# A change to a kernel

A Trainium2 kernel in raw Bass. Each change is traced through the code before it is run; then its result is given, and at the end why.

## The inputs

From the reference program:

~~~python
D_MODEL = 1024
BATCH = 1
SEQ = 256
DEPTH = 1
A_HEADS = 8
A_HEAD_DIM = 64
A_WIDTH = A_HEADS * A_HEAD_DIM
IDX_HEADS = 4
IDX_DIM = 64
TOPK_MAX = 256
B_HEADS = 8
B_NOPE_DIM = 64
B_ROPE_DIM = 32
B_QK_DIM = B_NOPE_DIM + B_ROPE_DIM
B_V_DIM = 64
B_WIDTH = B_HEADS * B_V_DIM
Q_LORA = 256
KV_LORA = 128
ROPE_THETA = 10000.0
REL_BUCKETS = 32
REL_MAX_DIST = 128
N_BRANCHES = 2
D_FF = 4 * D_MODEL
Q_BLOCK = 128
EPS = 1e-6
NEG_INF = -1e30
IN_SIZES = (A_WIDTH, A_HEAD_DIM, A_HEAD_DIM, IDX_HEADS * IDX_DIM, IDX_DIM, IDX_HEADS,
            Q_LORA, KV_LORA, B_ROPE_DIM, N_BRANCHES * D_MODEL)
D_IN = sum(IN_SIZES)
DEPTH_2 = 2
N_MIXERS = 2
N_HEADS = 16
HEAD_DIM = 64
ATTN_WIDTH = N_HEADS * HEAD_DIM
A_KV_HEADS = 2
A_WINDOW = 128
B_KV_HEADS = 2
CMP_BLOCK = 32
CMP_STRIDE = 16
CMP_HIDDEN = 256
SEL_BLOCK = 64
SEL_TOPK = 16
SEL_LOCAL = 2
B_WINDOW = 512
REL_MAX_DIST_2 = 1024
D_FF_2 = -(-(8 * D_MODEL) // (3 * 256)) * 256
BLOCK_Q = 128
SEL_QCHUNK = 64
RMS_EPS = 1e-6
def setup_inputs(seed=0):
    out = dict(first_inputs(seed))
    for name, value in second_inputs(seed + 1).items():
        if name != "x":
            out[name + "_2"] = value
    return out
def setup_inputs(seed=0):
    import zlib
    import numpy as np
    out = dict(_drawn_inputs(seed))
    spreads = {}
    factors = {'b_gate': 8.0,
     'q_latent_norm_g': 8.0,
     'kv_latent_norm_g': 8.0,
     'mlp_norm_g': 3.018,
     'attn_norm_2': 3.616,
     'a_b_qkv_2': 4.778,
     'a_sinks_2': 4.181,
     'b_cmp_pos_2': 4.162}
    for name, (base, spread) in spreads.items():
        noise = np.random.default_rng([zlib.crc32(name.encode()), seed]).standard_normal(out[name].shape)
        drawn = base * np.exp(spread * noise) if base else spread * noise
        out[name] = jnp.asarray(drawn.astype(out[name].dtype))
    for name, factor in factors.items():
        out[name] = (out[name] * factor).astype(out[name].dtype)
    return out
~~~

## The kernel

This version passes the check below. Parts that the changes do not touch are left out, as marked.

~~~python
import numpy as np
T = 256
D = 1024
LOG_STARTS = [16, 19, 21, 24, 27, 31, 35, 40, 46, 52, 59, 67, 77, 87, 99, 113]
LOG_STARTS_2 = [16, 21, 27, 35, 46, 59, 77, 99, 128, 166, 216, 280, 363]
HI_SLOTS = 8
ST_PAIRS = 6
STAG = 4
FIRST_FILL = ([("uq", 1)] + [("g", i) for i in range(2, 7)] + [("aq", 0), ("aq", 1), ("g", 7), ("aq", 2), ("g", 8), ("aq", 3)]
              + [("g", i) for i in range(9, 16)])
def _schedule():
    s = [("akik", 0, 1024), ("iq", 0, 1024), ("iq", 1, 1024), ("avw", 0, 544), ("ckv", 0, 1024), ("cq", 0, 1024), ("cq", 1, 1024)]
    s += [("g", 0, 1024), ("kr", 0, 768), ("g", 1, 1024), ("ukv", 0, 1024), ("uq", 0, 1024)]
    s += [(name, i, 1024) for name, i in FIRST_FILL]
    s += [("ab", i, 1024) for i in range(8)]
    s += [("w_out", i, 1024) for i in range(8)]
    s += _mlp_order("ff", 32)
    s += [("swa_k", 0, 1024), ("swa_v", 0, 1024)] + [("swa_q", i, 1024) for i in range(8)]
    s += [("swa_o", i, 1024) for i in range(8)]
    s += _mlp_order("gu0", 22)
    s += [("nsa_kv", 0, 1024), ("nsa_kv", 1, 1024)]
    s += [("cw1", i, 1024) for i in range(8)]
# ... lines 23 to 27 left out
def _mlp_order(kind, n):
    s = []
    ups = ["ff1"] if kind == "ff" else ["gate", "up"]
    for f in range(n):
        s += [(kind + "_" + u, f, 1024) for u in ups]
        if 2 <= f and f - 2 < n - STAG:
            s += [(kind + "_down", f - 2, 1024)]
    return s + [(kind + "_down", f, 1024) for f in range(n - STAG, n)]
# ... lines 36 to 56 left out
        first = n if n < 16 else 15 + sum(n >= x for x in LOG_STARTS)
# ... lines 58 to 66 left out
    def tile(m):
        k, n = m.shape
        return m.reshape(k // 128, 128, n).transpose(1, 0, 2).reshape(128, -1)
    def cols(m, a, n=128):
        return tile(m[:, a:a + n])
# ... lines 72 to 137 left out
    def __init__(self, sem):
        self.sem, self.ops, self.count, self.seen = sem, [], 0, {}
    def wait(self, marks):
        if marks is None:
            return
        if isinstance(marks, list):
            for m in marks:
                self.wait(m)
            return
        sem, value = marks
        if self.seen.get(sem.name, 0) < value:
            self.seen[sem.name] = value
            self.ops.append(lambda e: e.wait_ge(sem, value))
    def do(self, f, *marks):
        self.wait(list(marks))
        self.ops.append(f)
    def mark(self, f, *marks):
        self.wait(list(marks))
        sem = self.sem
        self.ops.append(lambda e: f(e).then_inc(sem, 1))
        self.count += 1
        return (sem, self.count)
    def run(self, e):
        for op in self.ops:
            op(e)
class Port:
    def __init__(self, sem):
        self.sem, self.value = sem, 0
    def send(self, lane, out, src, *marks):
        lane.wait(list(marks))
        sem = self.sem
        lane.ops.append(lambda e: e.dma_start(out, src).then_inc(sem, 16))
        self.value += 16
        return (sem, self.value)
def _program(nc, io, sched):
# ... lines 173 to 175 left out
    ACT, ALU, AX = mybir.ActivationFunctionType, mybir.AluOpType, mybir.AxisListType
    pe = Lane(nc.alloc_semaphore("pe"))
    act = Lane(nc.alloc_semaphore("act"))
    dve = Lane(nc.alloc_semaphore("dve"))
    pool = Lane(nc.alloc_semaphore("pool"))
    sp = Lane(nc.alloc_semaphore("sp"))
    def port(name):
        return Port(nc.alloc_semaphore(name))
# ... lines 184 to 190 left out
    def at(name, shape, dt, offset):
        return nc.alloc_sbuf_tensor_at(name, shape, dt, offset=offset)
    def work(name, shape, dt, offset):
        return at(name, shape, dt, WK0 + offset)
# ... lines 195 to 197 left out
    XT = at("XT", [128, 8, 256], F32, X0)
    HTH = at("HTH", [128, 8, 256], F32R, HT0)
    HTL = at("HTL", [128, 8, 256], F32R, HT0 + 8192)
    OTH = at("OTH", [128, 8, 256], F32R, OT0)
    OTL = at("OTL", [128, 8, 256], F32R, OT0 + 8192)
    idc = at("idc", [128, 512], F32, CS0)
    col = at("col", [128, 128], F32, CS0 + 2048)
# ... lines 205 to 207 left out
    RR = at("RR", [128, 4, 256], F32, CS0 + 3840)
# ... lines 209 to 216 left out
    SQ = work("SQ", [128, 8, 256], F32, 0)
    causal = idc[:, 128:512]
    def gain(i, k):
        return col[:, 8 * i + k:8 * i + k + 1]
    invf, sgn, late, epsc, quarter, eps2 = (col[:, c:c + 1] for c in (101, 102, 103, 104, 121, 122))
    nought = col[:, 123:125]
    bank = [nc.alloc_psum_tensor(f"bank{i}", [128, 512], F32) for i in range(8)]
    free = [[] for _ in range(8)]
    def mm(out, l, r, start, stop, *marks):
        pe.do(lambda e: e.matmul(out, l, r, start=start, stop=stop), *marks)
    def mm_end(out, l, r, start, *marks):
        return pe.mark(lambda e: e.matmul(out, l, r, start=start, stop=True), *marks)
    def turn(out, src, n, *marks):
        return pe.mark(lambda e: e.transpose(out, src, idc[0:n, 0:n]), *marks)
    def fn(out, src, func, *marks, bias=None, scale=1.0, accum=None):
        def go(e):
            if bias is None and accum is None:
                return e.activation(out, src, func, scale=scale)
            if bias is None:
                return e.activation(out, src, func, scale=scale, accum_out=accum)
            if accum is None:
                return e.activation(out, src, func, bias=bias, scale=scale)
            return e.activation(out, src, func, bias=bias, scale=scale, accum_out=accum)
        return act.mark(go, *marks)
    def cp(out, src, *marks, scale=1.0):
        return fn(out, src, ACT.Copy, *marks, scale=scale)
    def tt(lane, out, a, b, op, *marks):
        return lane.mark(lambda e: e.tensor_tensor(out, a, b, op), *marks)
    def ts(lane, out, a, s1, op1, *marks, s2=None, op2=None):
        if op2 is None:
            return lane.mark(lambda e: e.tensor_scalar(out, a, s1, None, op1), *marks)
        return lane.mark(lambda e: e.tensor_scalar(out, a, s1, s2, op1, op2), *marks)
    def stt(out, a, s, b, op1, op2, *marks):
        return dve.mark(lambda e: e.scalar_tensor_tensor(out, a, s, b, op1, op2), *marks)
    def top(out, a, b, least, *marks):
        return dve.mark(lambda e: e.tensor_tensor_reduce(out, a, b, -1.0, 3.0e38, ALU.add, ALU.min, least), *marks)
    def recip(out, a, *marks):
        return dve.mark(lambda e: e.reciprocal(out, a), *marks)
    def dcopy(out, a, *marks):
        return dve.mark(lambda e: e.tensor_copy(out, a), *marks)
    def f32(ap):
        return ap.bitcast(F32)
# ... lines 259 to 263 left out
    def load_pair(q):
        if 2 * q >= n_slabs:
            return
        old = [done[s] for s in (2 * (q - ST_PAIRS), 2 * (q - ST_PAIRS) + 1) if s >= 0]
        loaded[2 * q] = loaded[2 * q + 1] = pair_port[q % ST_PAIRS].send(sp, stage[:, q % ST_PAIRS], io["stream"][q], old)
    low_todo, pool_helps = [], [0]
    def split_high(j):
        w = sched[j][2]
        hi_mark[j] = cp(hi[:, j % HI_SLOTS, 0:w], stage[:, j // 2 % ST_PAIRS, j % 2, 0:w], loaded[j], done.get(j - HI_SLOTS))
        low_todo.append(j)
    def split_low():
        while low_todo:
            j = low_todo.pop(0)
            s = (slice(None), j // 2 % ST_PAIRS, j % 2, slice(0, sched[j][2]))
            lane = pool if j % 2 < pool_helps[0] else dve
            lo_mark[j] = tt(lane, lo[s], stage[s], f32(hi[:, j % HI_SLOTS, 0:sched[j][2]]), ALU.subtract, hi_mark[j])
    class Slab:
        def __init__(self, j):
            self.j = j
            self.h = hi[:, j % HI_SLOTS]
            self.l = lo[:, j // 2 % ST_PAIRS, j % 2]
    place = [0]
    def take(name, i):
        j = place[0]
        assert sched[j][0:2] == (name, i), (sched[j], name, i)
        while j not in hi_mark:
            split_high(pending.pop(0))
        if j not in lo_mark:
            split_low()
        place[0] += 1
        return Slab(j)
    def give(w, mark):
        done[w.j] = mark
        if w.j % 2 == 1:
            load_pair(w.j // 2 + ST_PAIRS)
        if w.j + HI_SLOTS < n_slabs:
            pending.append(w.j + HI_SLOTS)
    def splits(n):
        split_low()
        for _ in range(min(n, len(pending))):
            split_high(pending.pop(0))
    soon = []
    def soon_now():
        while soon:
            soon.pop(0)()
    class Rows:
        def __init__(self, h, l, n):
            self.h, self.l = h, l
            self.hm, self.lm = [None] * n, [None] * n
# ... lines 313 to 328 left out
    def features(*args):
        for p in features_in_parts(*args):
            pass
        return p
    def tokens(out, w, at_, n, src, k, m, start, end, *marks):
        xh, xl = src.h[:, k, 128 * m:128 * m + 128], src.l[:, k, 128 * m:128 * m + 128]
        mm(out, xh, w.h[:, at_:at_ + n], start, False, hi_mark[w.j], src.hm[k], *marks)
        mm(out, xh, w.l[:, at_:at_ + n], False, False, lo_mark[w.j])
        return pe.mark(lambda e: e.matmul(out, xl, w.h[:, at_:at_ + n], start=False, stop=end), src.lm[k])
    def ring_of(*banks):
        at_ = [0]
        def next_():
            at_[0] += 1
            return banks[(at_[0] - 1) % len(banks)]
        return next_
    roots_todo = []
    sq_read = [None]
    def gains_high(rows, k, g, *marks):
        rows.hm[k] = cp(HTH[:, k, :], XT[:, k, :], *marks, scale=g)
    def gains_low(rows, k, g):
        rows.lm[k] = stt(HTL[:, k, :], XT[:, k, :], g, f32(HTH[:, k, :]), ALU.mult, ALU.subtract, rows.hm[k])
    def square(sq, k, *marks, scale=1.0):
        return fn(sq[:, k, :], XT[:, k, :], ACT.Square, *marks, scale=scale)
    def add_squares(sq, k, q, total):
        if k >= 6:
            return total if k == 6 else total + [tt(dve, sq[:, 6, :], sq[:, 6, :], sq[:, 7, :], ALU.add, q)]
        return [q] if k == 0 else [tt(pool, sq[:, 0, :], sq[:, 0, :], sq[:, k, :], ALU.add, q, total)]
    def sum_of(out, sq, total, *marks):
        for i, m in enumerate(total):
            p = pe.mark(lambda e, i=i: e.matmul(out, ones[:, :], sq[:, 6 * i, :], start=i == 0, stop=i == len(total) - 1), m, ones_mark, *marks)
        sq_read[0] = p
        return p
    def root_of(b, total):
        i = root["n"] = 1 - root["n"]
        R = root["R"] = RR[:, i, :]
        p = sum_of(bank[b][:, 0:256], SQ, total, free[b])
        r = fn(R, bank[b][:, 0:256], ACT.Sqrt, p, col_mark, bias=epsc, scale=1.0 / 1024)
        free[b] = [r]
        root["m"] = recip(R, R, r)
    def accumulate_tile(w, src, k, n, start, end):
        out = bank[n // 2][:, 256 * (n % 2):256 * (n % 2) + 256]
        c = 128 * n
        mm(out, w.h[:, c:c + 128], src.h[:, k, :], start and n % 2 == 0, False, hi_mark[w.j], src.hm[k], free[n // 2] if start else None)
        mm(out, w.l[:, c:c + 128], src.h[:, k, :], False, False, lo_mark[w.j])
        return pe.mark(lambda e: e.matmul(out, w.h[:, c:c + 128], src.l[:, k, :], start=False, stop=end), src.lm[k])
    def accumulate(w, src, k, start):
        for n in range(8):
            p = accumulate_tile(w, src, k, n, start, False)
        return p
# ... lines 378 to 383 left out
    def warm_root():
        fn(small[0:1, 100:101], small[0:1, 101:102], ACT.Sqrt, one_cell)
    def last_products(ws, src, ks, b):
        for w, k in zip(ws, ks):
            for n in (2 * b, 2 * b + 1):
                p = accumulate_tile(w, src, k, n, False, w is ws[-1] and n % 2 == 1)
            done[w.j] = p
        return p
    def add_bank(b, p, bias=None):
        x = XT[:, 2 * b:2 * b + 2, :]
        y = bank[b][:, :].rearrange("p (k t) -> p k t", k=2)
        if bias is None:
            d = [tt(dve, x[:, i], y[:, i], x[:, i], ALU.add, p) for i in range(2)]
        else:
            d = [stt(x[:, i], y[:, i], gain(bias, 2 * b + i), x[:, i], ALU.add, ALU.add, p) for i in range(2)]
        free[b] = [d[1]]
        return d
# ... lines 401 to 423 left out
    def two_roots(b, total, inner, g):
# ... lines 425 to 428 left out
        R = root["R"] = RR[:, i, :]
# ... lines 430 to 441 left out
    def some_later(n):
        for _ in range(min(n, len(later))):
            later.pop(0)()
    root = {"n": 0, "R": RR[:, 0, :], "m": None}
    def one_tile(name, i, m=128):
        b = next_bank()
        w = take(name, i)
        p = features(bank[b][0:m, 0:256], w, 0, 8, m, rows, 0, free[b])
        while roots_todo:
            roots_todo.pop(0)(next_bank())
        return b, w, p
    def scaled(out, src, *marks, at_=slice(0, 128)):
        return tt(dve, out, src, root["R"][at_], ALU.mult, root["m"], *marks)
    GT = work("GT", [128, 16, 256], F32, 0)
    Q96 = work("Q96", [128, 8, 256], F32, 16384)
    K96 = work("K96", [128, 8, 256], F32, 24576)
    VB = work("VB", [128, 2, 512], F32, 32768)
    CS = work("CS", [128, 256], F32, 36864)
    DG = work("DG", [128, 4, 128], F32, 37888)
    IQ = work("IQ", [128, 4, 256], F32R, 40960)
    IK = work("IK", [128, 2, 256], F32R, 45056)
# ... lines 463 to 465 left out
    SC = work("SC", [128, 384], F32, 53248)
    WKS = work("WKS", [128, 384], F32, 54784)
    MASK = work("MASK", [128, 384], BF16, 56320)
    AK = work("AK", [128, 2, 256], F32R, 57344)
    AV = work("AV", [128, 2, 64], F32, 59392)
    CTH = work("CTH", [128, 3, 256], F32R, 8192)
    CTL = work("CTL", [128, 3, 256], F32R, 11264)
    SQC = work("SQC", [128, 3, 256], F32, 66560)
    CR = work("CR", [128, 3, 256], F32, 69632)
    PA = work("PA", [128, 4, 384], F32, 60416)
    PTA = work("PTA", [128, 3, 384], F32, 69632)
    KR = work("KR", [128, 2, 256], F32, 14336)
    AQ = work("AQ", [128, 4, 256], F32R, 16384)
    ZK = work("ZK", [128, 256], F32, 74240)
    ZR = work("ZR", [128, 4, 256], F32, 75264)
    RT = work("RT", [128, 8, 256], F32, 16384)
    NB = at("NB", [128, 384], F32, OT0)
    NM = at("NM", [128, 384], F32, OT0 + 1536)
    TBC = at("TBC", [128, 256], F32, OT0 + 3072)
    NP = at("NP", [128, 384], F32, OT0 + 8192)
    NI = at("NI", [128, 384], I32, OT0 + 9728)
    POSR = at("POSR", [128, 256], I32, OT0 + 11264)
    TAB = work("TAB", [64, 32], F32, 33792)
    ONE = work("ONE", [64, 3, 384], F32, 29184)
    VR = work("VR", [16, 3, 384], F32, 60416)
    U = work("U", [128, 3, 256], F32, 25600)
    UH = work("UH", [128, 6, 256], F32R, 28672)
    UL = work("UL", [128, 6, 256], F32R, 34816)
    MGH = work("MGH", [128, 8, 256], F32R, 24576)
    MGL = work("MGL", [128, 8, 256], F32R, 32768)
    BR = work("BR", [128, 6, 256], F32, 16384)
    SQ2 = work("SQ2", [128, 8, 256], F32, 60416)
    col_mark = port("columns").send(sp, col[:, :], io["columns"])
# ... lines 499 to 516 left out
    tab_mark = [tab_neg, tab_port.send(pool, TBC[:, :], bass.AP(io["rel_bias"].tensor, 0, [[0, 128], [1, 256]]))]
    pool.wait(tab_neg)
    rows = Rows(HTH, HTL, 8)
    def start_tile(k):
        gains_high(rows, k, gain(0, k), x_mark[k // 2], col_mark)
        gains_low(rows, k, gain(0, k))
# ... lines 523 to 543 left out
    MAGIC = 12582912.0
# ... lines 545 to 551 left out
    PI_ = 3.1415925
    def reduce_by(part, c, rest):
        angle.append(stt(rr, part, -two_pi[c], rest, ALU.mult, ALU.add, angle[-1]))
    def wrap():
        angle.append(ts(dve, rr, rr, quarter, ALU.add, angle[-1]))
        angle.append(ts(dve, t6, rr, float(np.pi), ALU.is_gt, angle[-1], s2=-float(2 * np.pi), op2=ALU.mult))
        angle.append(tt(dve, rr, rr, t6, ALU.add, angle[-1]))
        angle.append(ts(dve, rr, rr, PI_, ALU.min, angle[-1], s2=-PI_, op2=ALU.max))
# ... lines 560 to 568 left out
        angle_steps.append(lambda n=n: reduce_by(kl if n % 2 else kh, n // 2, rr if n else ang))
    angle_steps.append(wrap)
    def some_angle(n):
        for _ in range(min(n, len(angle_steps))):
            angle_steps.pop(0)()
    def both_halves(src, own, outs, marks, scale):
        here, there = slice(64 * own, 64 * own + 64), slice(64 - 64 * own, 128 - 64 * own)
        a = cp(outs[0][here], src[here], marks, scale=scale)
        b = cp(outs[0][there], src[here], marks, scale=scale)
        c = stt(outs[1][here], src[here], scale, f32(outs[0][here]), ALU.mult, ALU.subtract, b)
        d = stt(outs[1][there], src[here], scale, f32(outs[0][here]), ALU.mult, ALU.subtract, b)
        return [b, d]
    def stacked(out, src, own, mark, bias=None, *marks):
        here, there = slice(64 * own, 64 * own + 64), slice(64 - 64 * own, 128 - 64 * own)
        if bias is None:
            marks = [cp(out[here], src[here], mark, *marks)]
            soon.append(lambda: marks.append(tt(dve, out[there], src[here], f32(out[here]), ALU.subtract, marks[0])))
        else:
            marks = [fn(out[here], src[here], ACT.Identity, mark, *marks, bias=bias[here])]
            soon.append(lambda: marks.append(stt(out[there], src[here], bias[here], f32(out[here]), ALU.add, ALU.subtract, marks[0])))
        return marks
    zr_read = [None] * 4
    zr_at = [0]
    def scaled_tile(src, *marks, m=128):
        i = zr_at[0] = (zr_at[0] + 1) % 4
        return i, scaled(ZR[0:m, i, :], src, zr_read[i], *marks, at_=slice(0, m))
# ... lines 595 to 616 left out
    sq_read[0] = p
    def toeplitz(out, which, heads, first, n, p, *marks):
        for a in range(4):
            src = bass.AP(io["scratch"].tensor, 12288 * 16 * which + 127 - 32 * a + first, [[383, 32], [12288, heads], [1, n]])
            m = p.send(pool, out[32 * a:32 * a + 32], src, s_mark, *marks)
        return m
# ... lines 623 to 633 left out
    def latent(name, i, c, n):
        b, w, p = one_tile(name, i)
        lat_raw[c] = cp(CR[:, c, :], bank[b][:, 0:256], p)
        lat_sq[c] = fn(SQC[:, c, :], bank[b][:, 0:256], ACT.Square, p, scale=float(n) ** -0.5)
        free[b] = [lat_sq[c]]
        give(w, p)
# ... lines 640 to 662 left out
    def tile_in_parts(name, i, evacuate):
        b = next_bank()
        w = take(name, i)
        for p in features_in_parts(bank[b][:, 0:256], w, 0, 8, 128, rows, 0, free[b]):
            if p is not None:
                evacuate(i, b, p)
                give(w, p)
            yield
    def gate_out(i, b, p, hold=False):
        j, z = scaled_tile(bank[b][:, 0:256], p)
        free[b] = [z]
        def open_gate():
            gate_mark[i] = zr_read[j] = fn(GT[:, i, :], ZR[:, j, :], ACT.Tanh, z, bgh_mark, sq_read[0],
                                           [kr_copies, q_mark[7]] if i >= 8 else None, bias=bgh[:, i:i + 1], scale=0.5)
        if hold:
            held.append(open_gate)
        else:
            open_gate()
    def at_once(tile_):
        for _ in tile_:
            pass
# ... lines 684 to 704 left out
    fc = small[:, 106:110]
    d = stt(fc.rearrange("p (c m) -> p c m", c=2), s1c.unsqueeze(1).to_broadcast([128, 2, 2]), 1e-6,
            bank[b][:, 0:4].rearrange("p (c m) -> p c m", c=2), ALU.mult, ALU.add, p, s1_mark)
    free[b] = [d]
    a = fn(fc, fc, ACT.Sqrt, d)
    d = recip(fc, fc, a)
    diagonals = tt(dve, DG[:, :, :], idc[:, 0:128].unsqueeze(1).to_broadcast([128, 4, 128]), fc.unsqueeze(2).to_broadcast([128, 4, 128]), ALU.mult, d, idc_mark)
    rope_mark = fn(CS[:, :], rr, ACT.Sin, angle[-1], scale=sgn)
    s1 = s0 = None
# ... lines 714 to 718 left out
    def topk_round():
        r, m = topk["r"], topk["m"]
        if r == 8:
            return
        src = SC if r == 0 else WKS
        best = [dve.mark(lambda e, o=o: e.max(small[:, 32 + 8 * o:40 + 8 * o], src[:, blocks[o]]), m[o]) for o in range(2)]
        topk["m"] = [dve.mark(lambda e, o=o: e.match_replace(WKS[:, blocks[o]], small[:, 32 + 8 * o:40 + 8 * o], src[:, blocks[o]], -3.0e38), best[o]) for o in range(2)]
        topk["r"] = r + 1
# ... lines 727 to 730 left out
    give(w, p)
    d1 = tt(dve, KR[64:96, 0, :], ZR[64:96, i, :], CS[64:96, :], ALU.mult, z, rope_mark)
    d2 = tt(dve, KR[64:96, 1, :], ZR[0:32, i, :], CS[0:32, :], ALU.mult)
    zr_read[i] = d2
    kr_mark = tt(dve, KR[64:96, 0, :], KR[64:96, 0, :], KR[64:96, 1, :], ALU.add, d1, d2)
    kr_port = port("keys")
    for c in (64, 96):
        kr_copies = kr_port.send(sp, K96[c:c + 32, :, :], KR[64:96, 0:1, :].to_broadcast([32, 8, 256]), kr_mark, p)
    b = next_bank()
    p = mm_end(bank[b][:, :], ones[:, :], DG[:, :, :].rearrange("p c t -> p (c t)"), True, diagonals, free[b])
    ct = Rows(CTH, CTL, 3)
    for c in (2, 0, 1):
        o = 256 * (c // 2)
        z = tt(dve, CR[:, c, :], CR[:, c, :], bank[b][:, o:o + 256], ALU.mult, lat_raw[c], p)
        ct.hm[c] = cp(CTH[:, c, :], CR[:, c, :], z, scale=col[:, 72 + c:73 + c])
    free[b] = [z]
    for c in (2, 0, 1):
        ct.lm[c] = stt(CTL[:, c, :], CR[:, c, :], col[:, 72 + c:73 + c], f32(CTH[:, c, :]), ALU.mult, ALU.subtract, ct.hm[c])
    next_bank = ring_of(4, 5, 6, 7, 3, 0, 1, 2)
    splits(1)
    at_once(tile_in_parts("g", 1, lambda *a: gate_out(*a, hold=True)))
    topk_round()
    topk_round()
    SCALE = float(np.float32(96.0) ** np.float32(-0.5))
    def latent_queries(i):
        w = take("uq", i)
        for o in range(4):
            h = 4 * i + o
            b = next_bank()
            p = features(bank[b][:, 0:256], w, 256 * o, 2, 128, ct, 0, free[b])
            a = cp(Q96[0:64, h, :], bank[b][0:64, 0:256], p, rope_mark, scale=SCALE)
            d = stt(Q96[64:128, h, :], bank[b][64:128, 0:256], SCALE, CS[64:128, :], ALU.mult, ALU.mult, p, rope_mark)
            free[b] = q_mark[h] = [a, d]
# ... lines 764 to 769 left out
    for i in range(4):
        b = next_bank()
        p = features(bank[b][:, 0:256], w, 128 * i, 1, 128, ct, 2, free[b])
        k_mark[2 * i] = cp(K96[0:64, 2 * i, :], bank[b][0:64, 0:256], p)
        k_mark[2 * i + 1] = dcopy(K96[0:64, 2 * i + 1, :], bank[b][64:128, 0:256], p)
        free[b] = [k_mark[2 * i], k_mark[2 * i + 1]]
    v_mark = []
    for m in range(2):
        b = next_bank()
        p = tokens(bank[b][:, :], w, 512, 512, ct, 2, m, True, True, free[b])
        v_mark.append(cp(VB[:, m, :], bank[b][:, :], p))
        free[b] = [v_mark[m]]
    give(w, p)
# ... lines 783 to 786 left out
    fallback_sem = nc.alloc_semaphore("fallback")
    def fallback(e):
        count = [0]
        def step(ins):
            ins.then_inc(fallback_sem, 1)
            count[0] += 1
            e.wait_ge(fallback_sem, count[0])
        for q, c, n in ((1, 0, 256), (0, 256, 128)):
            step(e.tensor_tensor(NI[:, c:c + n], posq[:, q:q + 1].to_broadcast([128, n]), POSR[:, 0:n], ALU.subtract))
        step(e.tensor_copy(NP[:, :], NI[:, :]))
        step(e.tensor_scalar(NP[:, :], NP[:, :], 0.0, None, ALU.max))
# ... lines 798 to 808 left out
    def choose(e):
        value = e.value_load(flagi[0:1, 0:1])
        with e.If(value):
            fallback(e)
    def row_stat(slot, which, i):
        c = 48 + 24 * which + 6 * slot + i
        return small[:, c:c + 1]
    class Soft:
        def __init__(self, slot, marks):
            self.slot, self.marks = slot, marks
            self.exp, self.ready = [], []
        def scores(self, i, out, src, bias, *marks):
            m = top(out, src, bias, row_stat(self.slot, 0, i), self.marks, *marks)
            self.exp.append(fn(out, out, ACT.Exp, m, bias=row_stat(self.slot, 0, i), scale=-1.0, accum=row_stat(self.slot, 1, i)))
            return m
        def inverse_sums(self, n):
            c = 72 + 6 * self.slot
            return recip(small[:, c:c + n], small[:, c:c + n], self.exp)
    def two_heads_out(b, tile_, mark):
        a = ot.hm[tile_] = cp(OTH[:, tile_, :], bank[b][:, 0:256], mark, ot_read[0])
        marks = free[b] = [a]
        def low():
            ot.lm[tile_] = tt(dve, OTL[:, tile_, :], bank[b][:, 0:256], f32(OTH[:, tile_, :]), ALU.subtract, a)
            marks.append(ot.lm[tile_])
        soon.append(low)
    ot = Rows(OTH, OTL, 8)
    ot_read = [None]
    class Heads:
        def __init__(self, n, P, PT, p_starts, products, biases, value, scale_on, tile_of):
            self.n, self.P, self.PT = n, P, PT
            self.p_read, self.pt_read = [None] * 4, [None] * 3
            self.starts, self.products, self.biases = p_starts, products, biases
            self.value, self.scale_on, self.tile_of = value, scale_on, tile_of
            self.soft, self.pt = {}, {}
        def step(self, t, fill):
            soon_now()
            if 0 <= t - 1 < self.n:
                self.weights(t - 1)
            if t < self.n:
                b = t % 2
                p = self.products(t, b)
            if 0 <= t - 2 < self.n:
                self.turn(t - 2)
            if t < self.n:
                s = self.soft[t] = Soft(t % 4, [self.p_read[t % 4]])
                for i, (c, n, src, bias) in enumerate(self.biases(t, b)):
                    m = s.scores(i, self.P[:, t % 4, c:c + n], src, bias, p)
                free[b] = [m]
            fill(0)
            if 0 <= t - 3 < self.n:
                self.by_values(t - 3)
            fill(1)
        def weights(self, h):
            s = self.soft[h]
            r = s.inverse_sums(2)
            for i, (c, n) in enumerate(((self.starts[1], 256), (self.starts[0], 128))):
                x = self.P[:, h % 4, c:c + n]
                if self.scale_on is act:
                    s.ready.append(cp(x, x, r, scale=row_stat(s.slot, 1, i)))
                else:
                    s.ready.append(ts(dve, x, x, row_stat(s.slot, 1, i), ALU.mult, r))
        def turn(self, h):
            b = 4 + h % 2
            for i, c in enumerate(self.starts):
                p = turn(bank[b][:, 128 * i:128 * i + 128], self.P[:, h % 4, c:c + 128], 128, self.soft[h].ready, free[b])
            self.p_read[h % 4] = p
            self.pt[h] = cp(self.PT[:, h % 3, :], bank[b][:, 0:384], p, self.pt_read[h % 3])
            free[b] = [self.pt[h]]
        def by_values(self, h):
            b, own, pt = 6 + h // 2 % 2, h % 2, self.PT[:, h % 3]
            v, c, marks = self.value(h)
            rows_ = slice(64 * own, 64 * own + 64)
            mm(bank[b][rows_, 0:256], v[:, 0, c:c + 64], pt[:, 0:256], True, False, self.pt[h], marks, free[b])
            p = self.pt_read[h % 3] = mm_end(bank[b][rows_, 128:256], v[:, 1, c:c + 64], pt[:, 256:384], False)
            if own:
                two_heads_out(b, self.tile_of(h), p)
    class Filler:
        def __init__(self, tiles):
            self.jobs = list(tiles)
            self.now = None
        def parts(self, n):
            for _ in range(n):
                while True:
                    if self.now is None:
                        if not self.jobs:
                            return
                        self.now = self.jobs.pop(0)()
                    try:
                        next(self.now)
                        break
                    except StopIteration:
                        self.now = None
    next_bank = ring_of(2, 3)
    q96_read, aq_mark, aq_read = [None], {}, {}
    def first_products(h, b):
        if h < 8:
            ks = [q_mark[h], k_mark[h], kr_copies]
            mm(bank[b][:, 0:256], Q96[:, h, 128:256], K96[:, h, :], True, True, ks, free[b])
            q96_read[0] = mm_end(bank[b][:, 256:384], Q96[:, h, 0:128], K96[:, h, 0:128], True)
            return q96_read[0]
        h -= 8
        mm(bank[b][:, 0:384], identb[:, :], MASK[:, :], True, False, mask_mark[0], identb_mark, free[b])
        for i in range(2):
            mm(bank[b][:, 0:256], AQ[:, h % 4, 128:256], AK[:, i, :], False, False, aq_mark[h], ak_mark)
        mm(bank[b][:, 256:384], AQ[:, h % 4, 0:128], AK[:, 0, 0:128], False, False)
        aq_read[h] = mm_end(bank[b][:, 256:384], AQ[:, h % 4, 0:128], AK[:, 1, 0:128], False)
        return aq_read[h]
    def first_biases(h, b):
        x = causal if h < 8 else B1[:, h - 8]
        dve.wait(b1_mark[0] if h >= 8 else [idc_mark, s_mark])
        return [(0, 256, bank[b][:, 0:256], x[:, 0:256]), (256, 128, bank[b][:, 256:384], x[:, 256:384])]
    def first_values(h):
        return (VB, 64 * h, v_mark) if h < 8 else (AV, 0, av_mark)
    def aq_out(i, b, p):
        j, z = scaled_tile(bank[b][:, 0:256], p)
        free[b] = [z]
        for o in range(2):
            h = 2 * i + o
            aq_mark[h] = stacked(AQ[:, h % 4, :], ZR[:, j, :], o, z, None, q96_read[0], aq_read.get(h - 4))
        zr_read[j] = [aq_mark[2 * i], aq_mark[2 * i + 1]]
    mask_mark, b1_mark = [None], [None]
    first = Heads(16, PA, PTA, (256, 0, 128), first_products, first_biases, first_values, act, lambda h: (h // 2 + 4) % 8)
    jobs = {"g": lambda i: tile_in_parts("g", i, gate_out), "aq": lambda i: tile_in_parts("aq", i, aq_out), "uq": latent_queries}
    filler = Filler([lambda n=n, i=i: jobs[n](i) for n, i in FIRST_FILL])
    pool_helps[0] = 2
    for t in range(19):
        def fill(i):
            if i == 0:
                filler.parts(2)
            else:
                filler.parts(1)
                topk_round()
                splits(2)
        first.step(t, fill)
        if t == 2:
            ak_mark = both_halves(ZK, 0, (AK[:, 0, :], AK[:, 1, :]), zk, 0.125)
# ... lines 945 to 948 left out
        if t == 5:
            e1 = tt(dve, WKS[:, :], WKS[:, :], SC[:, :], ALU.is_equal, topk["m"])
            mask_mark[0] = stt(MASK[:, :], WKS[:, :], -1e30, causal, ALU.mult, ALU.min, e1)
            toeplitz(B1[:, :, 0:256], 0, 8, 0, 256, b_port, mask_mark[0])
            b1_load = toeplitz(B1[:, :, 256:384], 0, 8, 128, 128, b_port)
            pool.wait([flag_mark, b1_load, tab_mark, pos_mark, kr_copies])
            pool.do(choose)
            b1_mark[0] = pool.mark(lambda e: e.memset(flag[:, 4:5], 0.0))
    soon_now()
    pool_helps[0] = 0
    assert topk["r"] == 8 and not filler.jobs
    mg = Rows(MGH, MGL, 8)
    next_bank = ring_of(4, 5, 6, 7)
    branch = {}
    def branch_tile(i):
        w = take("ab", i)
# ... lines 965 to 967 left out
        o = 3 * (i % 2)
        x1 = stt(BR[:, o, :], GT[:, i, :], 1.0, bank[b][:, 0:256], ALU.add, ALU.mult, p, gate_mark[i], aq_read[7], branch.get(i - 2))
        x2 = stt(BR[:, o + 1, :], GT[:, 8 + i, :], 1.0, bank[b][:, 256:512], ALU.add, ALU.mult, gate_mark[8 + i])
        free[b] = [x2]
        a = tt(pool, BR[:, o + 2, :], BR[:, o, :], BR[:, o + 1, :], ALU.add, x1, x2)
        h = mg.hm[i] = cp(MGH[:, i, :], BR[:, o + 2, :], a, p, scale=0.5)
        branch[i] = mg.lm[i] = stt(MGL[:, i, :], BR[:, o + 2, :], 0.5, f32(MGH[:, i, :]), ALU.mult, ALU.subtract, h)
        give(w, p)
        splits(1)
    def project(name, src, done_by, g, **more):
        for i in range(done_by, 8 - STAG):
            w = take(name, i)
            give(w, accumulate(w, src, i, i == 0))
            splits(2)
        ks = range(8 - STAG, 8)
        return finish([take(name, i) for i in ks], src, ks, g, **more)
# ... lines 984 to 988 left out
    u_read = [done[place[0] - 1]] * 6
    def feed_forward(kind, n, activate, g, **more):
        def down(f, start):
            w = take(kind + "_down", f)
            give(w, accumulate(w, ur, f % 6, start))
            u_read[f % 6] = done[w.j]
        for f in range(n):
            activate(f)
            some_later(2)
            splits(1)
            if 2 <= f and f - 2 < n - STAG:
                down(f - 2, f == 2)
            splits(2)
        ws = [take(kind + "_down", f) for f in range(n - STAG, n)]
        out = finish(ws, ur, [f % 6 for f in range(n - STAG, n)], g, **more)
        u_read[:] = [done[ws[-1].j]] * 6
        return out
    def split_u(f, u):
        h = ur.hm[f % 6] = cp(UH[:, f % 6, :], U[:, f % 3, :], u, u_read[f % 6])
        ur.lm[f % 6] = tt(dve, UL[:, f % 6, :], U[:, f % 3, :], f32(UH[:, f % 6, :]), ALU.subtract, h)
    def relu_squared(f):
        b, w, p = one_tile("ff_ff1", f)
        r = stt(U[:, f % 3, :], bank[b][:, 0:256], 0.0, root["R"], ALU.max, ALU.mult, p, root["m"], ur.hm[(f - 3) % 6] if f >= 3 else u_read[0])
        free[b] = [r]
        split_u(f, fn(U[:, f % 3, :], U[:, f % 3, :], ACT.Square, r))
        give(w, p)
    rows = feed_forward("ff", 32, relu_squared, 3, between=2)
    BT = work("BT", [128, 16, 258], F32, 8192)
    QS = work("QS", [128, 4, 256], F32R, 40960)
    KW = work("KW", [128, 2, 2, 388], F32R, 45056)
    VS = work("VS", [128, 2, 128], F32, 55552)
    KF = work("KF", [128, 256], F32, 57600)
    VT = work("VT", [128, 256], F32, 58624)
    PB = work("PB", [128, 4, 388], F32, 59648)
    PTB = work("PTB", [128, 3, 384], F32, 67008)
    bias2_port = port("bias2")
    sink_copy = pool.mark(lambda e: e.tensor_copy(BT[:, :, 256], col[:, 105:121]), branch[7])
    bt_mark = [sink_copy, toeplitz(BT[:, :, 0:256], 1, 16, 0, 256, bias2_port, branch[7])]
    kb_mark = ts(dve, kb8[:, 0:1], col[:, 99:100], 0.125, ALU.mult)
    zeros = [cp(KW[:, :, :, c:c + 2].rearrange("p g a c -> p (g a) c"), nought.unsqueeze(1).to_broadcast([128, 4, 2]), branch[7], col_mark) for c in (256, 386)]
    next_bank = ring_of(4, 5, 6, 7)
    b, w, p = one_tile("swa_k", 0)
    i, z = scaled_tile(bank[b][:, 0:256], p)
    free[b] = [z]
    give(w, p)
    kf = zr_read[i] = fn(KF[:, :], ZR[:, i, :], ACT.Identity, z, kb_mark, bias=kb8[:, 0:1], scale=0.125)
    b, w, p = one_tile("swa_v", 0)
    i, z = scaled_tile(bank[b][:, 0:256], p)
    free[b] = [z]
    give(w, p)
    vt = zr_read[i] = fn(VT[:, :], ZR[:, i, :], ACT.Identity, z, bias=col[:, 100:101])
    kw_mark = {}
    for g_ in range(2):
        here, there = slice(64 * g_, 64 * g_ + 64), slice(64 - 64 * g_, 128 - 64 * g_)
        m_ = []
        for rows_ in (here, there):
            for c, n in ((0, 256), (258, 128)):
                m_.append(cp(KW[rows_, g_, 0, c:c + n], KF[here, 0:n], kf))
        for rows_ in (here, there):
            for c, n in ((0, 256), (258, 128)):
                m_.append(tt(dve, KW[rows_, g_, 1, c:c + n], KF[here, 0:n], f32(KW[here, g_, 0, c:c + n]), ALU.subtract, m_[:4]))
        kw_mark[g_] = m_
    qs_mark, qs_read = {}, {}
    def swa_query(i, b, p):
        j, z = scaled_tile(bank[b][:, 0:256], p)
        free[b] = [z]
        for o in range(2):
            h = 2 * i + o
            qs_mark[h] = stacked(QS[:, h % 4, :], ZR[:, j, :], o, z, col[:, 91 + i:92 + i], qs_read.get(h - 4))
        zr_read[j] = [qs_mark[2 * i], qs_mark[2 * i + 1]]
    def values_turned(dst, src, mark):
        b = next_bank()
        for m in range(2):
            p = turn(bank[b][:, 128 * m:128 * m + 128], src[:, 128 * m:128 * m + 128], 128, mark, free[b])
        a = cp(dst, bank[b][:, 0:256].rearrange("p (m c) -> p m c", m=2), p)
        free[b] = [a]
        return a, p
    bt_read = []
    def swa_products(h, b):
        k = KW[:, h // 8]
        q = QS[:, h % 4, :]
        mm(bank[b][:, 0:258], q[:, 128:256], k[:, 0, 0:258], True, False, qs_mark[h], kw_mark[h // 8], zeros, free[b])
        mm(bank[b][:, 0:258], q[:, 128:256], k[:, 1, 0:258], False, True)
        mm(bank[b][:, 258:388], q[:, 0:128], k[:, 0, 258:388], True, False)
        qs_read[h] = mm_end(bank[b][:, 258:388], q[:, 0:128], k[:, 1, 258:388], False)
        return qs_read[h]
    def swa_biases(h, b):
        dve.wait(bt_mark)
        return [(0, 257, bank[b][:, 0:257], BT[:, h, 0:257]), (258, 129, bank[b][:, 258:387], BT[:, h, 128:257])]
    next_bank = ring_of(2, 3)
    for i in range(2):
        at_once(tile_in_parts("swa_q", i, swa_query))
        soon_now()
        some_later(2)
        splits(2)
    v_mark2, _ = values_turned(VS[:, :, :], VT, vt)
    swa = Heads(16, PB, PTB, (258, 0, 128), swa_products, swa_biases, lambda h: (VS, 64 * (h // 8), v_mark2), dve, lambda h: h // 2)
    filler = Filler([lambda i=i: tile_in_parts("swa_q", i, swa_query) for i in range(2, 8)])
    def attention_fill(t, i):
        filler.parts(1 if t % 2 == 0 else 1 - i)
        if i:
            some_later(1)
            splits(1)
    pool_helps[0] = 2
    for t in range(19):
        swa.step(t, lambda i: attention_fill(t, i))
    pool_helps[0] = 0
    soon_now()
    bt_read = [free[0], free[1]]
    some_later(8)
    next_bank = ring_of(4, 5, 6, 7)
    rows = project("swa_o", ot, 0, 4, bias=8)
    ot_read[0] = done[place[0] - 1]
    TH = work("TH", [128, 2, 2, 256], F32, 40960)
    def swiglu(kind):
        def activate(f):
            z_, t_ = TH[:, f % 2, 0, :], TH[:, f % 2, 1, :]
            b1, w1, p1 = one_tile(kind + "_gate", f)
            z = scaled(z_, bank[b1][:, 0:256], p1)
            free[b1] = [z]
            give(w1, p1)
            h = fn(t_, z_, ACT.Tanh, z, ur.hm[(f - 2) % 6], scale=0.5)
            y = stt(z_, t_, 1.0, z_, ALU.add, ALU.mult, h)
            y = tt(pool, t_, z_, root["R"], ALU.mult, y, root["m"])
            splits(1)
            b2, w2, p2 = one_tile(kind + "_up", f)
# ... lines 1115 to 1118 left out
        return activate
    bt2_mark = toeplitz(BT[:, :, 0:256], 2, 16, 0, 256, port("bias3"), bt_read)
    W2 = work("W2", [128, 384], F32, 72192)
    POS = work("POS", [128, 2, 2, 16], F32, 73728)
    w2_port = port("compress")
    w2_port.send(pool, W2[:, :], io["cmp_w2"], ot_read[0])
    w2_mark = w2_port.send(pool, POS[:, :, :, :], io["cmp_pos"])
    rows = feed_forward("gu0", 22, swiglu("gu0"), 5)
    KK = work("KK", [128, 2, 2, 528], F32R, 45056)
    FL = work("FL", [128, 2, 480], F32, 57600)
    FH = work("FH", [128, 2, 480], F32R, 61440)
    FLO = work("FLO", [128, 2, 480], F32R, 65280)
    PRE = work("PRE", [32, 2, 256], F32, 69120)
    HD = work("HD", [128, 4, 32], F32, 71168)
    HE = work("HE", [128, 4, 32], F32, 71680)
    PN = work("PN", [128, 3, 784], F32, 57600)
    PTN = work("PTN", [128, 2, 768], F32, 67008)
    PCT = work("PCT", [64, 2, 256], F32, 73152)
    PC = work("PC", [128, 3, 2, 48], F32, 0)
    GG = work("GG", [128, 2, 48], F32, 1152)
    GR = work("GR", [48, 256], F32, 1536)
    BD = work("BD", [48, 2, 128], F32, 2560)
# ... lines 1141 to 1144 left out
    def nsa_tile(name, i, m=128):
        b, w, p = one_tile(name, i, m)
        j, z = scaled_tile(bank[b][0:m, 0:256], p, m=m)
        free[b] = [z]
        give(w, p)
        splits(2)
        return j, z
    flat_mark = []
    for kv in range(2):
        i, z = nsa_tile("nsa_kv", kv)
        add = []
        for g_ in range(2):
            here = slice(64 * g_, 64 * g_ + 64)
            src = ZR[here, i, :].rearrange("p (a j o) -> p o j a", j=8, o=2)
            for odd in range(2):
                out = FL[64 * odd:64 * odd + 64, kv, :].rearrange("p (j h c) -> p h j c", h=2, c=15)[:, g_]
                for jj in range(2):
                    ps = POS[here, kv, odd, 8 * jj:8 * jj + 8].unsqueeze(2).to_broadcast([64, 8, 15])
                    add.append(tt(dve, out[:, 8 * jj:8 * jj + 8, :], src[:, odd, :, jj:jj + 15], ps, ALU.add, z, w2_mark))
        zr_read[i] = add
        a = cp(FH[:, kv, :], FL[:, kv, :], add)
        flat_mark.append([a, tt(dve, FLO[:, kv, :], FL[:, kv, :], f32(FH[:, kv, :]), ALU.subtract, a)])
    kk_zero = cp(KK[:, :, :, 271:272].rearrange("p g a c -> p (g a) c"), nought[:, 0:1].unsqueeze(1).to_broadcast([128, 4, 1]), ot_read[0])
    pc_zero = pool.mark(lambda e: e.memset(PC[:, :, :, :], 0.0), sq_read[0])
    bd_zero = pool.mark(lambda e: e.memset(BD[:, :, :], 0.0), sq_read[0])
    pb = next_bank()
    for kv in range(2):
        b = next_bank()
        for i in range(4):
            w = take("cw1", 4 * kv + i)
            for k in range(4):
                j = 4 * i + k
                xh, xl = (x[:, kv, 30 * j:30 * j + 30] for x in (FH, FLO))
                wh, wl = (x[:, 256 * k:256 * k + 256] for x in (w.h, w.l))
                mm(bank[b][0:30, 0:256], xh, wh, j == 0, False, flat_mark[kv], hi_mark[w.j], free[b] if j == 0 else None)
                mm(bank[b][0:30, 0:256], xh, wl, False, False, lo_mark[w.j])
                p = pe.mark(lambda e, b=b, xl=xl, wh=wh, j=j: e.matmul(bank[b][0:30, 0:256], xl, wh, start=False, stop=j == 15))
            if i < 3:
                give(w, p)
                splits(1)
        pre = cp(PRE[0:30, kv, :], bank[b][0:30, 0:256], p)
        free[b] = [pre]
        give(w, p)
    i, z = nsa_tile("nsa_kv", 2)
    kk_mark = [kk_zero]
    kk_mark += [both_halves(ZR[:, i, :], g_, (KK[:, g_, 0, 0:256], KK[:, g_, 1, 0:256]), z, 0.125) for g_ in range(2)]
    zr_read[i] = kk_mark[1:]
    for kv in range(2):
# ... lines 1193 to 1198 left out
    free[pb] = [hx]
    d = tt(dve, y_, x_, x_, ALU.mult, hx)
    d = ts(dve, y_, y_, 0.044715, ALU.mult, d, s2=1.0, op2=ALU.add)
    d = tt(dve, y_, y_, x_, ALU.mult, d)
    a = fn(y_, y_, ACT.Tanh, d, scale=float(np.sqrt(2.0 / np.pi)))
    gelu2 = stt(y_, y_, 1.0, x_, ALU.add, ALU.mult, a)
    i, z = nsa_tile("nsa_kv", 4)
    s = [both_halves(ZR[:, i, :], g_, (KK[:, g_, 0, 272:528], KK[:, g_, 1, 272:528]), z, 0.125) for g_ in range(2)]
    kk_mark += s
    zr_read[i] = s
    b = next_bank()
    mm(bank[b][:, 0:30], W2[:, 0:128], HE[:, 0, 0:30], True, False, gelu2, free[b])
    p = mm_end(bank[b][:, 0:30], W2[:, 128:256], HE[:, 1, 0:30], False)
    s = []
    for g_ in range(2):
        ps = bank[b][:, 15 * g_:15 * g_ + 15]
        s.append(cp(KK[:, g_, 0, 256:271], ps, p, scale=0.0625))
    for g_ in range(2):
        ps = bank[b][:, 15 * g_:15 * g_ + 15]
        d = stt(KK[:, g_, 1, 256:271], ps, 0.0625, f32(KK[:, g_, 0, 256:271]), ALU.mult, ALU.subtract, s)
    kk_mark += [s, d]
    free[b] = [d]
    b = next_bank()
    for g_ in range(2):
        mm(bank[b][0:15, 64 * g_:64 * g_ + 64], HE[:, 2, 15 * g_:15 * g_ + 15], W2[:, 256:320], True, False, free[b])
        p = mm_end(bank[b][0:15, 64 * g_:64 * g_ + 64], HE[:, 3, 15 * g_:15 * g_ + 15], W2[:, 320:384], False)
    bd_mark = []
    for g_ in range(2):
        bd_mark.append(cp(BD[0:15, g_, 0:64], bank[b][0:15, 64 * g_:64 * g_ + 64], p, bd_zero, scale=0.5))
        bd_mark.append(cp(BD[32:47, g_, 64:128], bank[b][0:15, 64 * g_:64 * g_ + 64], p, scale=0.5))
    free[b] = [bd_mark[-1]]
    i, z = nsa_tile("nsa_kv", 3)
# ... lines 1231 to 1245 left out
    def nsa_query(i, b, p):
        j, z = scaled_tile(bank[b][:, 0:256], p)
        free[b] = [z]
        for o in range(2):
            h = 2 * i + o
            qs_mark[h] = stacked(QS[:, h % 4, :], ZR[:, j, :], o, z, None, qs_read.get(h - 4))
        zr_read[j] = [qs_mark[2 * i], qs_mark[2 * i + 1]]
    n_soft, n_pt = {}, {}
    pn_read, ptn_read, pc_read, pct_read = [None] * 3, [None] * 2, [None] * 3, [None] * 2
    SA, SB = (0, 2), (1, 3)
    def nsa_products(h):
        k, q = KK[:, h // 8], QS[:, h % 4, :]
        a, b = SA[h % 2], SB[h % 2]
        for i, (bk, c, n, m, kc) in enumerate(((a, 0, 272, 1, 0), (a, 272, 144, 0, 256), (b, 0, 256, 1, 272), (b, 256, 128, 0, 0))):
            mm(bank[bk][:, c:c + n], q[:, 128 * m:128 * m + 128], k[:, 0, kc:kc + n], True, False, qs_mark[h], kk_mark, free[bk])
            p = mm_end(bank[bk][:, c:c + n], q[:, 128 * m:128 * m + 128], k[:, 1, kc:kc + n], False)
            if i == 1:
                pa = p
        qs_read[h] = p
        return pa, p
    def nsa_scores(h, pa, p):
        a, b = SA[h % 2], SB[h % 2]
        pr, o = h // 2 % 3, 32 * (h % 2)
        P, C, bt = PN[:, h % 3], PC[:, pr], BT[:, h, :]
        s = n_soft[h] = Soft(h % 4, [pn_read[h % 3], bt2_mark])
        s.scores(4, P[:, 0:256], bank[a][:, 0:256], bt[:, 0:256], pa)
        s.scores(2, P[:, 640:768], bank[a][:, 288:416], bt[:, 128:256], pa)
        s.scores(3, C[:, 1, o:o + 15], bank[a][:, 256:271], bt[:, 31:256:16], pa, pc_zero, pc_read[pr])
        free[a] = [s.scores(0, C[:, 0, o:o + 7], bank[a][:, 272:279], bt[:, 159:256:16], pa)]
        s.scores(5, P[:, 256:512], bank[b][:, 0:256], bt[:, 0:256], p)
        free[b] = [s.scores(1, P[:, 512:640], bank[b][:, 256:384], bt[:, 128:256], p)]
    def nsa_weights(h):
        s = n_soft[h]
        c = 72 + 6 * s.slot
        r = s.inverse_sums(6)
        six = small[:, c:c + 6].rearrange("p (m b) -> p m b", m=2)
        r = tt(dve, six, six, GG[:, :, 3 * h:3 * h + 3], ALU.mult, r, gg_mark)
        P, C = PN[:, h % 3], PC[:, h // 2 % 3]
        o = 32 * (h % 2)
        for i, x in ((1, P[:, 512:640]), (4, P[:, 0:256]), (2, P[:, 640:768]), (5, P[:, 256:512]), (0, C[:, 0, o:o + 7]), (3, C[:, 1, o:o + 15])):
            s.ready.append(ts(dve, x, x, row_stat(s.slot, 1, i), ALU.mult, r))
# ... lines 1287 to 1306 left out
        g_, rows_ = h // 8, slice(64 * (h % 2), 64 * (h % 2) + 64)
        out = bank[6]
        first = True
# ... lines 1310 to 1351 left out
    OUT = work("OUT", [128, 8, 256], F32, 16384)
# ... lines 1353 to 1363 left out
        def _(e):
            sp.run(e)
        @block.scalar
        def _(e):
            act.run(e)
        @block.vector
        def _(e):
            dve.run(e)
        @block.gpsimd
        def _(e):
            pool.run(e)
        @block.tensor
        def _(e):
            pe.run(e)
def kernel(**inputs):
# ... lines 1379 to 1405 left out
    io = {k: nc.dram_tensor("in_" + k, v.shape, _mybir.dt.from_np(v.dtype), kind="ExternalInput").ap() for k, v in arrays.items()}
    io["out"] = nc.dram_tensor("out_0", (128, 8, 256), _mybir.dt.float32, kind="ExternalOutput").ap()
    io["scratch"] = nc.dram_tensor("scratch", (3, 16, 32, 384), _mybir.dt.float32, kind="Internal").ap()
# ... lines 1409 to 1412 left out
~~~

## The check

Each version is built for the chip and then run in the instruction-level simulator with its race detector on. The run must end, and the outputs must be finite and agree with the reference within bounds. A version can fail by a data race, a semaphore race, a deadlock, NaN or inf, wrong values, a read of memory that it has not written, or a refusal by the build. The simulator fills memory that was never written with NaN and refuses most reads of bytes that still belong to an earlier tile.

## Change 1, to the kernel above

~~~diff
--- before.py
+++ after.py
@@ -861,7 +861,7 @@
         def weights(self, h):
             s = self.soft[h]
             r = s.inverse_sums(2)
-            for i, (c, n) in enumerate(((self.starts[1], 256), (self.starts[0], 128))):
+            for i, (c, n) in enumerate(((self.starts[1], self.starts[2] + 128 - self.starts[1]), (self.starts[0], 128))):
                 x = self.P[:, h % 4, c:c + n]
                 if self.scale_on is act:
                     s.ready.append(cp(x, x, r, scale=row_stat(s.slot, 1, i)))
@@ -1013,19 +1013,22 @@
         split_u(f, fn(U[:, f % 3, :], U[:, f % 3, :], ACT.Square, r))
         give(w, p)
     rows = feed_forward("ff", 32, relu_squared, 3, between=2)
-    BT = work("BT", [128, 16, 258], F32, 8192)
+    BT = work("BT", [128, 16, 260], F32, 8192)
     QS = work("QS", [128, 4, 256], F32R, 40960)
-    KW = work("KW", [128, 2, 2, 388], F32R, 45056)
+    KW = work("KW", [128, 2, 2, 260], F32R, 45056)
     VS = work("VS", [128, 2, 128], F32, 55552)
     KF = work("KF", [128, 256], F32, 57600)
     VT = work("VT", [128, 256], F32, 58624)
     PB = work("PB", [128, 4, 388], F32, 59648)
     PTB = work("PTB", [128, 3, 384], F32, 67008)
     bias2_port = port("bias2")
-    sink_copy = pool.mark(lambda e: e.tensor_copy(BT[:, :, 256], col[:, 105:121]), branch[7])
-    bt_mark = [sink_copy, toeplitz(BT[:, :, 0:256], 1, 16, 0, 256, bias2_port, branch[7])]
+    bt_mark = [pool.mark(lambda e: e.memset(BT[:, :, 129:130], -1e30), branch[7])]
+    for c in (128, 258):
+        bt_mark.append(pool.mark(lambda e, c=c: e.tensor_copy(BT[:, :, c], col[:, 105:121])))
+    for c, first in ((0, 0), (130, 128)):
+        bt_mark.append(toeplitz(BT[:, :, c:c + 128], 1, 16, first, 128, bias2_port))
     kb_mark = ts(dve, kb8[:, 0:1], col[:, 99:100], 0.125, ALU.mult)
-    zeros = [cp(KW[:, :, :, c:c + 2].rearrange("p g a c -> p (g a) c"), nought.unsqueeze(1).to_broadcast([128, 4, 2]), branch[7], col_mark) for c in (256, 386)]
+    zeros = cp(KW[:, :, :, 128:130].rearrange("p g a c -> p (g a) c"), nought.unsqueeze(1).to_broadcast([128, 4, 2]), branch[7], col_mark)
     next_bank = ring_of(4, 5, 6, 7)
     b, w, p = one_tile("swa_k", 0)
     i, z = scaled_tile(bank[b][:, 0:256], p)
@@ -1038,15 +1041,17 @@
     give(w, p)
     vt = zr_read[i] = fn(VT[:, :], ZR[:, i, :], ACT.Identity, z, bias=col[:, 100:101])
     kw_mark = {}
+    def KWB(rows_, g_, a):
+        return KW[rows_, g_, a, :].rearrange("p (b c) -> p b c", b=2)[:, :, 0:128]
+    def keys_of(x):
+        return x.rearrange("p (b c) -> p b c", b=2)
     for g_ in range(2):
         here, there = slice(64 * g_, 64 * g_ + 64), slice(64 - 64 * g_, 128 - 64 * g_)
         m_ = []
         for rows_ in (here, there):
-            for c, n in ((0, 256), (258, 128)):
-                m_.append(cp(KW[rows_, g_, 0, c:c + n], KF[here, 0:n], kf))
+            m_.append(cp(KWB(rows_, g_, 0), keys_of(KF[here, :]), kf))
         for rows_ in (here, there):
-            for c, n in ((0, 256), (258, 128)):
-                m_.append(tt(dve, KW[rows_, g_, 1, c:c + n], KF[here, 0:n], f32(KW[here, g_, 0, c:c + n]), ALU.subtract, m_[:4]))
+            m_.append(tt(dve, KWB(rows_, g_, 1), keys_of(KF[here, :]), f32(KWB(here, g_, 0)), ALU.subtract, m_[:2]))
         kw_mark[g_] = m_
     qs_mark, qs_read = {}, {}
     def swa_query(i, b, p):
@@ -1069,12 +1074,12 @@
         q = QS[:, h % 4, :]
         mm(bank[b][:, 0:258], q[:, 128:256], k[:, 0, 0:258], True, False, qs_mark[h], kw_mark[h // 8], zeros, free[b])
         mm(bank[b][:, 0:258], q[:, 128:256], k[:, 1, 0:258], False, True)
-        mm(bank[b][:, 258:388], q[:, 0:128], k[:, 0, 258:388], True, False)
-        qs_read[h] = mm_end(bank[b][:, 258:388], q[:, 0:128], k[:, 1, 258:388], False)
+        mm(bank[b][:, 258:388], q[:, 0:128], k[:, 0, 0:130], True, False)
+        qs_read[h] = mm_end(bank[b][:, 258:388], q[:, 0:128], k[:, 1, 0:130], False)
         return qs_read[h]
     def swa_biases(h, b):
         dve.wait(bt_mark)
-        return [(0, 257, bank[b][:, 0:257], BT[:, h, 0:257]), (258, 129, bank[b][:, 258:387], BT[:, h, 128:257])]
+        return [(0, 258, bank[b][:, 0:258], BT[:, h, 0:258]), (258, 129, bank[b][:, 258:387], BT[:, h, 130:259])]
     next_bank = ring_of(2, 3)
     for i in range(2):
         at_once(tile_in_parts("swa_q", i, swa_query))
@@ -1082,7 +1087,7 @@
         some_later(2)
         splits(2)
     v_mark2, _ = values_turned(VS[:, :, :], VT, vt)
-    swa = Heads(16, PB, PTB, (258, 0, 128), swa_products, swa_biases, lambda h: (VS, 64 * (h // 8), v_mark2), dve, lambda h: h // 2)
+    swa = Heads(16, PB, PTB, (258, 0, 130), swa_products, swa_biases, lambda h: (VS, 64 * (h // 8), v_mark2), dve, lambda h: h // 2)
     filler = Filler([lambda i=i: tile_in_parts("swa_q", i, swa_query) for i in range(2, 8)])
     def attention_fill(t, i):
         filler.parts(1 if t % 2 == 0 else 1 - i)
~~~

### Trace

1. Hunks in order.
 - `Heads.weights`: the width of the second-block scaling becomes `starts[2] + 128 - starts[1]`; it touches P.
 - Buffers: `BT` rows go from 258 to 260 columns and `KW` rows from 388 to 260.
 - Bias setup: a Pool memset of column 129, two Pool copies of the sinks (columns 128 and 258), and two `toeplitz` loads on `bias2_port` where there was one.
 - `zeros`: one copy, to KW columns 128:130.
 - `KWB`/`keys_of`: the key copies become two-block patterns.
 - `swa_products`: the first query block takes `k[:, *, 0:130]`.
 - `swa_biases`: widths 258 and 129, BT slices 0:258 and 130:259.
 - `swa` starts: (258, 0, 130).

2. `weights`. For `first`, starts are (256, 0, 128), so the width is 128 + 128 - 0 = 256, unchanged. For `swa` it is 130 + 128 - 0 = 258, giving `P[:, h % 4, 0:258]`; `scores` with c=0, n=258 writes exactly those bytes. The other slice, 258:386, lies inside 258:387. All bytes read are written.

3. `BT` placement. 16·260·4 = 16640 bytes, from 8192 to 24832; before, the end was 24704. Do the extra 128 bytes meet a live buffer? `MGH` starts at 24576 and was already overlapped; `U` starts at 25600 and is clear. MGH is read by PE in the w_out projection, later than `branch[7]`. The printed part of `finish` is missing, so its exact Pool work cannot be quoted. The overlap with MGH tile 0 was there before for head 15, and the new writes sit at the same place on the Pool lane, so the growth adds no new neighbour. Space itself is not in question.

4. `KW` layout. A row of 260 splits as b=2, c=130; `KWB` writes 0:128 and 130:258. `zeros` writes 128:130. Columns 258:260 stay unwritten. Readers: `k[:, 0, 0:258]` and `k[:, 0, 0:130]`; both end before 258. The later fp32r pair behaves the same way. No unwritten byte is read.

5. KW copies. For g_=0, `m_` holds two ScalarE marks, then each subtraction waits on `m_[:2]`, which are exactly those two. The third append goes after them, so the slice is stable for the second trip. The input `f32(KWB(here, g_, 0))` was written by the first copy (rows_ = here). `here` for both inputs keeps one start quadrant. `zeros` is now a bare mark, and `Lane.wait` accepts a tuple through `list(marks)`. This closes.

6. Products. Second query block: bank columns 0:258 hold keys 0..127, two zero scores, keys 128..255. First query block: 258:388 holds keys 0..127 and zeros at 386, 387. Each group finishes before the other starts in that bank, so the second `start=True` clears bits but no data, as the Trainium skill states for the first matmul of a group. Output ends at 388 of 512 columns.

7. Biases. BT columns: 0..127 are Toeplitz 0..127, 128 the sink, 129 is -1e30, 130..257 are Toeplitz 128..255, 258 the sink. For the second block, 0:258 pairs keys and bias correctly. For the first, 130:259 is Toeplitz 128..255 plus the sink, the same values as the former 128:257. Does the -1e30 column spoil anything? `top` negates and takes the minimum, so 1e30 never wins; Exp of about -1e30 gives 0 in column 129. Finite, and the sums are unchanged. Turns read 258:386, 0:128 and 130:258, matching the value order in `by_values`.

8. Pool order. The memset waits on `branch[7]`; the two copies and the DMA issues follow the same wait on the Pool queue. They write disjoint columns, so no data dependency joins them. The later `bias3` load over 0:256 waits on `bt_read`, after VectorE consumed these columns.

9. Semaphore `bias2`. `toeplitz` issues four DMAs with `p.send`, each adding 16, and returns the last value. First call: 16, 32, 48, 64, returning (bias2, 64). Second call: 80, 96, 112, 128, returning (bias2, 128). Both go into `bt_mark`.

 Does anything hold the second four until the first four complete? Their marks are `s_mark` only; no wait on bias2 is placed on Pool. All eight are in flight together.

10. The waits. `dve.wait(bt_mark)` goes through the list: the pool marks, then 64, then 128. `self.seen.get(sem.name, 0) < value` holds for 64 (0 < 64), so `wait_ge(bias2, 64)` is emitted, then `wait_ge(bias2, 128)`. The first can be met by increments of any of the eight DMAs: four from the second call, or a mixture. The Trainium skill says DMAs from one issuer do not complete in order and that two in flight sharing a semaphore can meet a wait early.

 Is the data still safe? Yes: 128 is the sum of all eight, and VectorE reads BT only after it. So this is not a data race, but the wait at 64 is one that different increments can meet.

11. Comparison with the other shared ports. For B1 the first `toeplitz` return is dropped and only `b1_load`, the full 128, is waited on; `kr_copies` keeps only the last of two sends; `w2_port` drops its first mark. Formerly bias2's only wait was 64 of a total 64. So the changed list introduces a partial wait where the printed parallels have only totals. Only a detector that takes Pool-queue DMAs as completing in order would accept it, and nothing printed orders them.

12. Weighing. Layout, widths, bias alignment and PT order are consistent, and no unwritten column is read. The one fault found is the intermediate `wait_ge(bias2, 64)` on VectorE with eight unordered DMAs; it is present in the program on every schedule, though harmless to values because the wait at 128 follows. The forecast is a semaphore race, with passing left possible if an intermediate wait followed by the total is tolerated.

Verdict before the run: it fails with a semaphore race (chance of passing: 21 in 100).

### Result

The version failed with a semaphore race.

~~~text
SemaphoreRace: DVE (I-3390) waits for semaphore $124 bias2 >= 64, which can be met by Pool (I-6090) (incremented it to 16), Pool (I-6091) (incremented it to 32), Pool (I-6092) (incremented it to 48), Pool (I-6093) (incremented it to 64) and also by Pool (I-6094) (incremented it to 80), Pool (I-6095) (incremented it to 96), Pool (I-6096) (incremented it to 112), Pool (I-6097) (incremented it to 128): on hardware the wait may pass after either.
~~~

## Trying a fix

Steps 9 and 10 found this fault. Both `toeplitz` marks entered `bt_mark`, so DVE (I-3390) waits for bias2 >= 64, while Pool I-6090 to I-6093 and I-6094 to I-6097 are all in flight and may supply it. Only the total of 128 belongs in the list.

~~~diff
--- before.py
+++ after.py
@@ -1027,5 +1027,6 @@
         bt_mark.append(pool.mark(lambda e, c=c: e.tensor_copy(BT[:, :, c], col[:, 105:121])))
     for c, first in ((0, 0), (130, 128)):
-        bt_mark.append(toeplitz(BT[:, :, c:c + 128], 1, 16, first, 128, bias2_port))
+        bias_load = toeplitz(BT[:, :, c:c + 128], 1, 16, first, 128, bias2_port)
+    bt_mark.append(bias_load)
     kb_mark = ts(dve, kb8[:, 0:1], col[:, 99:100], 0.125, ALU.mult)
     zeros = cp(KW[:, :, :, 128:130].rearrange("p g a c -> p (g a) c"), nought.unsqueeze(1).to_broadcast([128, 4, 2]), branch[7], col_mark)
~~~

`dve.wait(bt_mark)` now emits one bias2 wait, for 128, which is the sum of all eight DMAs and cannot be met early. Both column blocks of `BT` have then landed. Buffers, widths and the Pool marks stay as they were. What remains is a second fault behind the first, likely in the larger `BT` over `MGH` or in a left-out line; the traced layout shows none, so passing is likely. Chance of passing: 89 in 100.

The patched version passed the check.

The run confirms that one wait for the total of `bias2` passes the check; the patched version was not run on a chip. The patch cures the fault for the check. It drops a partial wait and adds no order: all eight DMAs may still be in flight together, and the new layout stays whole. No overlap is given up. VectorE waited for 128 before the patch too, so what has landed when it reads `BT` is unchanged; the patch removes only the wait that the check refused. The forecast's doubt about `BT` over `MGH` brought no failure.

## Why change 1 failed

The check refuses a wait for at least a count when an increment that the wait did not count can fill that count in place of one that it counted and is ordered neither after the wait nor after the increments that it counted. The Trainium skill's DMA page gives the ground: two DMAs in flight on one semaphore can fill each other's count. Before the change, the port carried one group of four DMAs and one wait for their total, so no increment was left over.

On a chip. Only the checker objects to this; by the code and the pages no harm to the result on a chip follows (not run).

The trace in hindsight. The forecast was right, and by the reported cause. Steps 9 and 10 decided it, and both hold. Step 11's contrast holds too: `b1_load`, `kr_copies` and `w2_mark` each keep only the last mark of their port. Its remark about what kind of detector would accept the wait was a guess about the checker; the result settles that this one refuses it. Step 3 set aside the unseen part of `finish`, and the forecast did not rest on it. The patched version keeps the layout, the widths and the -1e30 column of steps 2 to 8, and its pass in the simulator supports those findings together, though no run tested any of them alone.

To carry over. When one DMA load becomes several on the same semaphore, look at each wait for less than the total: the later group's increments can meet it unless they are ordered after that wait or after the increments that it counts. Where neither order holds, wait only for the total or give each group its own semaphore.
